# A change to a kernel

A Trainium2 kernel in Tile. Each change is traced through the code before it is run; then its result is given, and at the end why.

## The inputs

From the reference program:

~~~python
D_MODEL = 1024
BATCH = 1
SEQ = 512
DEPTH = 1
ATTN_HEADS = 8
KV_HEADS = 2
HEAD_DIM = 64
GQA_GROUP = ATTN_HEADS // KV_HEADS
ATTN_WIDTH = ATTN_HEADS * HEAD_DIM
KV_WIDTH = KV_HEADS * HEAD_DIM
WINDOW = 128
ATTN_BLOCK = 128
ROPE_DIM = HEAD_DIM // 4
ROPE_THETA = 500000.0
RNN_WIDTH = D_MODEL // 2
RNN_HEADS = 8
RNN_HEAD_DIM = RNN_WIDTH // RNN_HEADS
CONV_WIDTH = 4
LRU_C = 8.0
MIX_WIDTH = ATTN_WIDTH + RNN_WIDTH
IN_WIDTH = ATTN_WIDTH + 2 * KV_WIDTH + 2 * RNN_WIDTH
PEER_HEADS = 8
PEER_N_KEYS = 128
PEER_N_EXPERTS = PEER_N_KEYS * PEER_N_KEYS
PEER_HALF_DIM = 128
PEER_TOPK = 16
PEER_CHUNK = 128
ALPHA = (2.0 * DEPTH) ** 0.25
BETA = (8.0 * DEPTH) ** -0.25
EPS = 1e-5
kernel_name = "hymba_hawk_swa_sink_peer_deepnorm"
_first_inputs = setup_inputs
_narrow_inputs = setup_inputs
~~~

The reference program's inputs, by name, type and shape:

~~~text
x: float32 [1, 512, 1024]
w_in: float32 [1024, 1792]
b_in: float32 [1792]
attn_sinks: float32 [8]
conv_w: float32 [4, 512]
conv_b: float32 [512]
gate_a_w: float32 [8, 64, 64]
gate_a_b: float32 [512]
gate_x_w: float32 [8, 64, 64]
gate_x_b: float32 [512]
lru_lambda: float32 [512]
norm_attn_g: float32 [512]
norm_rnn_g: float32 [512]
w_out: float32 [1024, 1024]
b_out: float32 [1024]
ln1_g: float32 [1024]
ln1_b: float32 [1024]
peer_w_q: float32 [1024, 2048]
peer_keys_1: float32 [128, 128]
peer_keys_2: float32 [128, 128]
peer_u: float32 [16384, 1024]
peer_v: float32 [16384, 1024]
ln2_g: float32 [1024]
ln2_b: float32 [1024]
~~~

## The kernel

This version passes the check below.

~~~python
import math
from contextlib import ExitStack
import numpy as np
import concourse.bass as bass
import concourse.tile as tile
from concourse import mybir
F32 = mybir.dt.float32
F16 = mybir.dt.float16
BF16 = mybir.dt.bfloat16
I32 = mybir.dt.int32
U32 = mybir.dt.uint32
AF = mybir.ActivationFunctionType
OP = mybir.AluOpType
AX = mybir.AxisListType.X
P = 128
S = 512
D = 1024
NT = 4
DC = 8
HEADS = 8
TOPK = 16
NKEY = 128
NEXP = NKEY * NKEY
ALPHA = 2.0 ** 0.25
EPS = 1e-5
WS = 64.0
GS = 16.0
NEG = -1e30
NG = 1
NL = 5
ND = NT - NG
NTOK = ND * P
TCH = 16
XT = NT - 1
X = 32
XG = P // X
UT = NTOK - X
NCH = UT // TCH
XCH = X // TCH
NQ = 2
EG = 8
NW = 64
UT_BUFS = 1
U_HEAD = 10
U_HEAD2 = 16
Q_POOL = 0.75
OLA = 4
X0 = 4
XN = 1
RES = 2
U_POOL = 0.0
U_ALT_END = 64
K2_BUFS = 8
RAW_BUFS = 4
W_BUFS = 3
GR_BUFS = 3
C_U = 2.0
C_N = 0.87
PRE = 10
T2_BUFS = 18
ROWN = [16, 8, 5, 4, 3, 2, 2, 2] + [1] * 8
ROWO = [sum(ROWN[:i]) for i in range(TOPK)]
NCAND = sum(ROWN)
HH = HEADS // 2
YH = 6
UTP = 0
LKP = 0
UV = 2
C_CONVW, C_CONVB, C_GAB, C_GXB, C_LAM, C_NA, C_NR, C_BZ, C_L1G, C_L1B = \
    0, 16, 20, 24, 28, 32, 36, 40, 48, 56
NCOL = 64
R_QKV, R_SINK, R_BOUT, R_L1G, R_L1B, R_L2G, R_L2B = 0, 768, 776, 1800, 2824, 3848, 4872
NROW = 5896
def layout(inp):
    g = {k: np.asarray(v) for k, v in inp.items()}
    f = np.float32
    c = np.ascontiguousarray
    x = g["x"][0]
    w_in = g["w_in"]
    b_in = g["b_in"]
    qperm = np.array([(kv * 4 + gg) * 64 + d for gg in range(4) for kv in range(2) for d in range(64)])
    cols = np.concatenate([qperm, np.arange(512, 1792)])
    def blocks(w):
        n = w.shape[1] // P
        return c(w.reshape(DC, P, n, P).transpose(2, 1, 0, 3))
    def col(v):
        return v.reshape(-1, P).T
    rows = np.concatenate([qperm, np.arange(512, 1024)])
    ga = np.zeros((4, P, P), f)
    gx = np.zeros((4, P, P), f)
    for h in range(8):
        r = (h % 2) * 64
        ga[h // 2, r:r + 64, r:r + 64] = g["gate_a_w"][h]
        gx[h // 2, r:r + 64, r:r + 64] = g["gate_x_w"][h]
    colpack = np.concatenate([
        g["conv_w"].reshape(4, 4, P).transpose(2, 1, 0).reshape(P, 16),
        col(g["conv_b"]), col(g["gate_a_b"]), col(g["gate_x_b"]), col(g["lru_lambda"]),
        col(g["norm_attn_g"][qperm]), col(g["norm_rnn_g"]), col(b_in[768:]),
        col(g["ln1_g"]), col(g["ln1_b"])], axis=1)
    rowpack = np.concatenate([b_in[cols][:768], g["attn_sinks"], g["b_out"], g["ln1_g"], g["ln1_b"],
                              g["ln2_g"], g["ln2_b"]])
    pos = np.arange(S, dtype=f)
    inv = (f(500000.0) ** (-np.arange(0, 16, 2, dtype=f) / f(16))).astype(f)
    ang = (pos[:, None] * inv[None, :]).astype(f)
    rot = np.stack([np.cos(ang), np.sin(ang)], axis=1).astype(f)
    tabs = np.array([ROWO, [0] + ROWN[:-1], list(range(TOPK))], f)
    qi = np.arange(P)[:, None]
    ki = np.arange(2 * P)[None, :]
    diff = P + qi - ki
    mask = np.where((diff >= 0) & (diff < 128), 0.0, NEG).astype(f)
    u = g["peer_u"]
    v = g["peer_v"]
    return {
        "xT": c(x.T.reshape(DC, P, S).transpose(1, 0, 2)),
        "x": c(x),
        "w_in": blocks(w_in[:, cols]),
        "w_out": c(g["w_out"][rows].reshape(DC, P, D)),
        "w_q": blocks(g["peer_w_q"]),
        "keys": c(np.stack([g["peer_keys_1"].T, g["peer_keys_2"].T], axis=1)),
        "gates": c(np.concatenate([ga, gx]).transpose(1, 0, 2)),
        "cols": c(colpack),
        "rows": c(rowpack),
        "uT": c(u.reshape(NKEY, P, DC, P).transpose(0, 3, 2, 1)),
        "u": c(u),
        "v": c(v),
        "rot": c(rot.reshape(NT, P, 16).transpose(1, 0, 2)),
        "mask": mask,
        "ident": np.eye(P, dtype=f),
        "tabs": c(np.broadcast_to(np.repeat(tabs.reshape(-1), TOPK)[None], (P, 3 * TOPK * TOPK))),
        "iota": c(np.broadcast_to(np.repeat(np.arange(P), 4).astype(f)[None], (P, 4 * P))),
    }
def program(tc, nc, a, out, dbg=None, stop=None):
    ctx = ExitStack()
    with ctx:
        _program(ctx, tc, nc, a, out, dbg or {}, stop)
def _program(ctx, tc, nc, a, out, dbg, stop):
    V, A, G, T = nc.vector, nc.scalar, nc.gpsimd, nc.tensor
    cp = ctx.enter_context(tc.tile_pool(name="cp", bufs=1))
    ps = ctx.enter_context(tc.tile_pool(name="ps", bufs=1, space=bass.MemoryType.PSUM))
    dr = ctx.enter_context(tc.tile_pool(name="dr", bufs=1, space=bass.MemoryType.DRAM))
    PB = {"u": 2, "v": 6}
    TORDER = list(range(NG, NT)) + list(range(NG))
    uid = [0]
    def mk(pool, shape, dt, tag, bufs):
        uid[0] += 1
        return pool.tile(shape, dt, name=f"{tag}_{uid[0]}", tag=tag, bufs=bufs)
    def bank(tag="v"):
        return mk(ps, [P, 512], F32, "ps" + tag, PB[tag])
    def const(shape, dt, name):
        return mk(cp, shape, dt, name, 1)
    def rowb(off, n):
        t = a["rows"]
        return bass.AP(tensor=t.tensor, offset=t.offset + off, ap=[[0, P], [1, n]])
    def dump(name, ap):
        if name in dbg:
            nc.sync.dma_start(dbg[name], ap)
    cols = const([P, NCOL], F32, "cols")
    ident = const([P, P], F32, "ident")
    keys = const([P, 2, P], F32, "keys")
    hh = const([P, DC, S], F16, "hh")
    hl = const([P, DC, S], F16, "hl")
    ahd = [mk(dr, [P, D], F32, f"ahd{t}", 1) for t in range(NT)]
    ah = {}
    ones = const([P, 1], F32, "ones")
    V.memset(ones, 1.0)
    def col(i):
        return cols[:, i:i + 1]
    def split(raw, hi, lo, pool=False):
        if pool:
            A.activation(raw, raw, AF.Copy, scale=WS)
            A.activation(hi, raw, AF.Copy)
            G.tensor_tensor(lo, raw, hi, op=OP.subtract)
        else:
            A.activation(hi, raw, AF.Copy, scale=WS)
            V.scalar_tensor_tensor(lo, raw, WS, hi, op0=OP.mult, op1=OP.subtract)
    def mm3(o, lh, ll, rh, rl, c, first, last):
        T.matmul(o, lh, rh, start=first, stop=False)
        T.matmul(o, lh, rl, start=False, stop=False)
        T.matmul(o, ll, rh, start=False, stop=last)
    def rsqrt(pool, v, tag):
        n = v.shape[1]
        y = mk(pool, [P, n], F32, tag + "y", 2)
        w = mk(pool, [P, n], F32, tag + "w", 2)
        hv = mk(pool, [P, n], F32, tag + "h", 2)
        V.tensor_scalar(w.bitcast(I32), v.bitcast(I32), 1, None, op0=OP.arith_shift_right)
        V.tensor_scalar(y.bitcast(I32), w.bitcast(I32), -1.0, float(0x5f3759df), op0=OP.mult, op1=OP.add)
        V.tensor_scalar(hv, v, -0.5, None, op0=OP.mult)
        for _ in range(3):
            V.tensor_tensor(w, y, y, op=OP.mult)
            V.tensor_tensor(w, w, hv, op=OP.mult)
            V.scalar_tensor_tensor(y, w, 1.5, y, op0=OP.add, op1=OP.mult)
        return y
    def layer_stats(pool, src, tag):
        st = mk(pool, [P, 2, 6], F32, tag + "st", 2)
        for i in range(2):
            V.bn_stats(st[:, i], src[:, i * 512:(i + 1) * 512])
        mv = mk(pool, [P, 2], F32, tag + "mv", 2)
        V.bn_aggr(mv, st)
        ve = mk(pool, [P, 1], F32, tag + "ve", 2)
        V.tensor_scalar(ve, mv[:, 1:2], EPS, None, op0=OP.add)
        return mv, rsqrt(pool, ve, tag)
    rp = ctx.enter_context(tc.tile_pool(name="rp", bufs=1))
    def raw4():
        return mk(rp, [P, 1024], F32, "raw", RAW_BUFS)
    def whl():
        h_ = mk(rp, [P, DC, P], F16, "wh", W_BUFS)
        l_ = mk(rp, [P, DC, P], F16, "wl", W_BUFS)
        return h_, l_
    T0 = NG * P
    W = []
    nu = [0]
    nact = [0]
    ncol = [0]
    vdone = [0]
    def u_mm(cut=(0, UT)):
        b = nu[0]
        nu[0] += 1
        r = raw4().rearrange("p (c e) -> p c e", c=DC)
        nc.sync.dma_start(r, a["uT"][b])
        wh, wl = whl()
        with tc.high_priority():
            split(r, wh, wl, b < U_ALT_END and int((b + 1) * U_POOL) > int(b * U_POOL))
        o = bank("v" if UV and 2 <= b < NW - 4 and b % UV == 0 else "u")[:, :UT]
        for c0, c1 in zip(cut, cut[1:]):
            for c in range(DC):
                mm3(o[:, c0:c1], wh[:, c], wl[:, c], hh[:, c, T0 + c0:T0 + c1], hl[:, c, T0 + c0:T0 + c1], c,
                    c == 0, c == DC - 1)
        return b, o
    def u_act(b, o):
        w, n = W[0][:, b % NW], min(ncol[0], UT) if b < NW else 0
        if n:
            tmp = mk(gp, [P, UT], F32, "utmp", UT_BUFS)
            A.activation(tmp[:, :n], o[:, :n], AF.Gelu_apprx_tanh, scale=1.0 / WS)
            (G if UTP else V).tensor_tensor(w[:, :n], w[:, :n], tmp[:, :n], op=OP.mult)
        if n < UT:
            A.activation(w[:, n:], o[:, n:], AF.Gelu_apprx_tanh, scale=1.0 / WS)
        nact[0] = b + 1
    def u_block():
        if nu[0] < min(NKEY, NW + vdone[0]):
            u_act(*u_mm())
    mix = ExitStack()
    mp = mix.enter_context(tc.tile_pool(name="mp", bufs=1))
    gw = mk(mp, [P, 8, P], F32, "gw", 1)
    rowq = mk(mp, [P, 776], F32, "rowq", 1)
    rot = mk(mp, [P, NT, 16], F32, "rot", 1)
    maskf = mk(mp, [P, 256], F32, "maskf", 1)
    maskb = mk(mp, [P, 256], BF16, "maskb", 1)
    identb = mk(mp, [P, P], BF16, "identb", 1)
    xh = mk(mp, [P, DC, S], F16, "xh", 1)
    xl = mk(mp, [P, DC, S], F16, "xl", 1)
    mh = mk(mp, [P, DC, S], F16, "mh", 1)
    ml = mk(mp, [P, DC, S], F16, "ml", 1)
    def t2():
        return mk(mp, [P, S], F32, "t2", T2_BUFS)
    def wblock(i):
        r = raw4().rearrange("p (c e) -> p c e", c=DC)
        nc.sync.dma_start(r, a["w_in"][i])
        return r
    zw = {}
    def zprep(i):
        r = wblock(i)
        wh, wl = whl()
        split(r, wh, wl)
        zw[i] = wh, wl
    def zblock(i):
        wh, wl = zw.pop(i)
        o = bank()
        for c in range(DC):
            mm3(o, wh[:, c], wl[:, c], xh[:, c], xl[:, c], c, c == 0, c == DC - 1)
        return o
    def xchunk(i):
        r = t2()
        nc.sync.dma_start(r, a["xT"][:, i])
        A.activation(xh[:, i], r, AF.Copy)
        V.tensor_tensor(xl[:, i], r, xh[:, i], op=OP.subtract)
    r6 = raw4().rearrange("p (c e) -> p c e", c=DC)
    zw[6] = whl()
    for k in range(2):
        ks = slice(4 * k, 4 * k + 4)
        nc.sync.dma_start(r6[:, ks], a["w_in"][6, :, ks])
        split(r6[:, ks], zw[6][0][:, ks], zw[6][1][:, ks])
        for i in range(4 * k, 4 * k + 4):
            xchunk(i)
    nc.sync.dma_start(cols, a["cols"])
    zprep(7)
    nc.sync.dma_start(gw, a["gates"])
    lam = cols[:, C_LAM:C_LAM + 4]
    sm = [mk(mp, [P, 4], F32, f"sp{i}", 1) for i in range(5)]
    V.tensor_scalar(sm[0], lam, -1.0, None, op0=OP.mult)
    V.tensor_tensor(sm[1], sm[0], lam, op=OP.min)
    A.activation(sm[1], sm[1], AF.Exp)
    V.tensor_scalar(sm[2], sm[1], 2.0, None, op0=OP.add)
    V.reciprocal(sm[2], sm[2])
    V.tensor_tensor(sm[1], sm[1], sm[2], op=OP.mult)
    V.tensor_tensor(sm[2], sm[1], sm[1], op=OP.mult)
    V.tensor_scalar(sm[3], sm[2], 1.0 / 17, 1.0 / 15, op0=OP.mult, op1=OP.add)
    for k in (13, 11, 9, 7, 5, 3, 1):
        V.tensor_tensor(sm[3], sm[3], sm[2], op=OP.mult)
        V.tensor_scalar(sm[3], sm[3], 1.0 / k, None, op0=OP.add)
    V.tensor_tensor(sm[3], sm[3], sm[1], op=OP.mult)
    V.tensor_scalar(sm[4], sm[0], 0.0, 4.0, op0=OP.max, op1=OP.mult)
    cc = mk(mp, [P, 4], F32, "cc", 1)
    V.scalar_tensor_tensor(cc, sm[3], 8.0, sm[4], op0=OP.mult, op1=OP.add)
    cch = mk(mp, [P, 4], F32, "cch", 1)
    V.tensor_scalar(cch, cc, 0.5, None, op0=OP.mult)
    ccn = mk(mp, [P, 4], F32, "ccn", 1)
    V.tensor_scalar(ccn, cc, -1.0, None, op0=OP.mult)
    hb = mk(mp, [P, 8], F32, "hb", 1)
    V.tensor_scalar(hb, cols[:, C_GAB:C_GAB + 8], 0.5, None, op0=OP.mult)
    XC, REC, HREC = {}, {}, {}
    def conv(c, o):
        xp = mk(mp, [P, S + 4], F32, "xp", 2)
        G.memset(xp[:, 0:3], 0.0)
        A.activation(xp[:, 3:3 + S], o, AF.Identity, scale=1.0 / WS, bias=col(C_BZ + c))
        xc = t2()
        w0 = C_CONVW + 4 * c
        V.tensor_scalar(xc, xp[:, 0:S], col(w0), col(C_CONVB + c), op0=OP.mult, op1=OP.add)
        for j in range(1, 4):
            V.scalar_tensor_tensor(xc, xp[:, j:j + S], col(w0 + j), xc, op0=OP.mult, op1=OP.add)
        XC[c] = xc
    def rgates(c):
        xc = XC[c]
        pr = bank()
        T.matmul(pr, gw[:, c], xc, start=True, stop=True)
        pi = bank()
        T.matmul(pi, gw[:, 4 + c], xc, start=True, stop=True)
        tr = t2()
        A.activation(tr, pr, AF.Tanh, scale=0.5, bias=hb[:, c:c + 1])
        ti = t2()
        A.activation(ti, pi, AF.Tanh, scale=0.5, bias=hb[:, 4 + c:5 + c])
        th = t2()
        A.activation(th, tr, AF.Tanh, scale=cch[:, c:c + 1], bias=cch[:, c:c + 1])
        A.activation(tr, tr, AF.Exp, scale=ccn[:, c:c + 1], bias=ccn[:, c:c + 1])
        V.tensor_scalar(tr, tr, 1.0, None, op0=OP.add)
        q = t2()
        V.scalar_tensor_tensor(q, th, 1.0, tr, op0=OP.add, op1=OP.mult)
        V.scalar_tensor_tensor(tr, q, 4.0, tr, op0=OP.subtract, op1=OP.mult)
        V.scalar_tensor_tensor(ti, ti, 1.0, xc, op0=OP.add, op1=OP.mult)
        G.tensor_tensor(ti, ti, tr, op=OP.mult)
        A.activation(tr, tr, AF.Identity, scale=-0.5, bias=mone)
        REC[c] = th, ti, tr
    mone = mk(mp, [P, 1], F32, "mone", 1)
    V.memset(mone, -1.0)
    def recur(c):
        th, ti, ra = REC[c]
        A.activation(th, th, AF.Sqrt, scale=1.0 / 16)
        V.scalar_tensor_tensor(ti, ti, -1.0, th, op0=OP.mult, op1=OP.mult)
        V.tensor_tensor_scan(th, ra, ti, 0.0, op0=OP.mult, op1=OP.add)
        HREC[c] = th
    wqh = mk(mp, [P, DC, 1024], F16, "woh", 1)
    wql = mk(mp, [P, DC, 1024], F16, "wol", 1)
    qT = mk(mp, [P, 4, S], F32, "qT", 1)
    kT = mk(mp, [P, S], F32, "kT", 1)
    zv = [mk(mp, [P, 768], F32, "z", 4) for _ in range(NT)]
    def qk_prep(i):
        r = wblock(i)
        split(r, wqh[:, :, i * P:(i + 1) * P], wql[:, :, i * P:(i + 1) * P])
    def qkv(t):
        ts = slice(t * P, (t + 1) * P)
        o1 = bank()
        o2 = bank()
        for i, (o, sl) in enumerate(((o1, slice(0, 512)), (o2[:, :256], slice(512, 768)))):
            for c in range(DC):
                f, l = c == 0, c == DC - 1
                T.matmul(o, xh[:, c, ts], wqh[:, c, sl], start=f, stop=False)
                T.matmul(o, xh[:, c, ts], wql[:, c, sl], start=False, stop=False)
                T.matmul(o, xl[:, c, ts], wqh[:, c, sl], start=False, stop=l)
        z = zv[t]
        V.scalar_tensor_tensor(z[:, :512], o1, 1.0 / WS, rowq[:, :512], op0=OP.mult, op1=OP.add)
        V.scalar_tensor_tensor(z[:, 512:], o2[:, :256], 1.0 / WS, rowq[:, 512:768], op0=OP.mult, op1=OP.add)
        zz = z[:, :640].rearrange("p (h d) -> p h d", d=64)
        ta, tb = zz[:, :, 0:8], zz[:, :, 8:16]
        cb = rot[:, t, None, 0:8].to_broadcast([P, 10, 8])
        sb = rot[:, t, None, 8:16].to_broadcast([P, 10, 8])
        w = [mk(mp, [P, 10, 8], F32, f"rw{i}", 1) for i in range(4)]
        V.tensor_tensor(w[0], ta, cb, op=OP.mult)
        V.tensor_tensor(w[1], tb, sb, op=OP.mult)
        V.tensor_tensor(w[2], tb, cb, op=OP.mult)
        V.tensor_tensor(w[3], ta, sb, op=OP.mult)
        V.tensor_tensor(ta, w[0], w[1], op=OP.subtract)
        V.tensor_tensor(tb, w[2], w[3], op=OP.add)
    def qk_T(t):
        ts = slice(t * P, (t + 1) * P)
        z = zv[t]
        tq = bank()
        for g in range(4):
            T.transpose(tq[:, g * P:(g + 1) * P], z[:, g * P:(g + 1) * P], ident)
        tk = bank()
        T.transpose(tk[:, :P], z[:, 512:640], ident)
        A.activation(kT[:, ts], tk[:, :P], AF.Copy)
        A.activation(qT[:, :, ts], tq.rearrange("p (g t) -> p g t", g=4), AF.Copy)
    ssp = mk(ps, [P, 512], F32, "psu", PB["u"])
    PT, PP, LAST = {}, {}, {}
    def att_scores(b, kv):
        lo = 64 * kv
        nk = 2 if b else 1
        W = nk * P
        k0 = (b - 1) * P if b else 0
        per = 2 if b else 4
        sc = []
        for g0 in range(0, 4, per):
            o = bank()
            for g in range(g0, g0 + per):
                oo = o[:, (g - g0) * W:(g - g0 + 1) * W]
                T.matmul(oo, qT[lo:lo + 64, g, b * P:(b + 1) * P], kT[lo:lo + 64, k0:k0 + W],
                         start=True, stop=False)
                T.matmul(oo, identb, maskb[:, 256 - W:], start=False, stop=True)
            sc.append(o)
        m = mk(mp, [P, 4], F32, "am", 2)
        for i, o in enumerate(sc):
            V.tensor_reduce(m[:, i * per:(i + 1) * per], o.rearrange("p (g k) -> p g k", g=per), axis=AX, op=OP.max)
        sk = rowq[:, R_SINK + 4 * kv:R_SINK + 4 * kv + 4]
        V.scalar_tensor_tensor(m, m, 0.125, sk, op0=OP.mult, op1=OP.max)
        nm = mk(mp, [P, 4], F32, "anm", 2)
        V.tensor_scalar(nm, m, -1.0, None, op0=OP.mult)
        es = mk(mp, [P, 4], F32, "aes", 2)
        V.tensor_tensor(es, sk, m, op=OP.subtract)
        A.activation(es, es, AF.Exp)
        pp = [t2().rearrange("p (g k) -> p g k", g=2) for _ in range(2)]
        p = [pp[g // 2][:, g % 2] for g in range(4)]
        den = mk(mp, [P, 4], F32, "aden", 2)
        for g in range(4):
            aa = A.activation(p[g][:, :W], sc[g // per][:, (g % per) * W:(g % per + 1) * W], AF.Exp, scale=0.125,
                         bias=nm[:, g:g + 1], accum_out=den[:, g:g + 1])
        V.tensor_tensor(den, den, es, op=OP.add)
        V.reciprocal(den, den)
        for g in range(4):
            va = V.tensor_scalar(p[g][:, :W], p[g][:, :W], den[:, g:g + 1], None, op0=OP.mult)
        PP[b, kv] = p, nk
        LAST[b, kv] = aa.ins, va.ins
    def att_T(b, kv):
        p, nk = PP.pop((b, kv))
        pts = []
        for kb in range(nk):
            o = bank()
            for g in range(4):
                T.transpose(o[:, g * P:(g + 1) * P], p[g][:, kb * P:(kb + 1) * P], ident)
            pt = t2()
            if kb == 0:
                A.activation(pt, o, AF.Copy)
            else:
                V.tensor_copy(pt, o)
            pts.append(pt)
        PT[b, kv] = pts
    ssq = mk(mp, [P, NT, 2], F32, "ssq", 1)
    def att_out(b):
        po = bank()
        for kv in range(2):
            pts = PT.pop((b, kv))
            for i, pt in enumerate(pts):
                vb = b - len(pts) + 1 + i
                T.matmul(po[64 * kv:64 * kv + 64, :], zv[vb][:, 640 + 64 * kv:704 + 64 * kv], pt,
                         start=(i == 0), stop=(i == len(pts) - 1))
        oT = t2()
        A.activation(oT, po, AF.Copy)
        sq = t2()
        G.tensor_tensor(sq, oT, oT, op=OP.mult)
        og = t2().rearrange("p (g t) -> p g t", g=4)
        G.tensor_tensor(og, oT.rearrange("p (g t) -> p g t", g=4),
                        cols[:, C_NA:C_NA + 4, None].to_broadcast([P, 4, P]), op=OP.mult)
        s_ = slice(b * P, (b + 1) * P)
        A.activation(mh[:, 0:4, s_], og, AF.Copy)
        V.tensor_tensor(ml[:, 0:4, s_], og, mh[:, 0:4, s_], op=OP.subtract)
        return sq
    def att_ssq(b, sq):
        for g in range(4):
            T.matmul(ssp[:, 8 * b + g:8 * b + g + 1], sq[:, g * P:(g + 1) * P], ones, start=True, stop=True)
    def rnn_out(c, o):
        gl = t2()
        A.activation(gl, o, AF.Gelu_apprx_tanh, scale=1.0 / WS, bias=col(C_BZ + 4 + c))
        rn = t2()
        G.tensor_tensor(rn, HREC[c], gl, op=OP.mult)
        sq = t2()
        G.tensor_tensor(sq, rn, rn, op=OP.mult)
        V.tensor_scalar(mh[:, 4 + c], rn, col(C_NR + c), None, op0=OP.mult)
        V.scalar_tensor_tensor(ml[:, 4 + c], rn, col(C_NR + c), mh[:, 4 + c], op0=OP.mult, op1=OP.subtract)
        return sq
    def rnn_ssq(c, sq):
        for t in range(NT):
            T.matmul(ssp[:, 8 * t + 4 + c:8 * t + 5 + c], sq[:, t * P:(t + 1) * P], ones, start=True, stop=True)
    zc = {}
    zc[6] = zblock(6)
    conv(0, zc[6])
    nc.sync.dma_start(ident, a["ident"])
    nc.sync.dma_start(rowq, rowb(0, 776))
    nc.sync.dma_start(rot, a["rot"])
    nc.sync.dma_start(maskf, a["mask"])
    zprep(8)
    zc[7] = zblock(7)
    conv(1, zc[7])
    zprep(9)
    zc[8] = zblock(8)
    conv(2, zc[8])
    rgates(0)
    for i in range(6):
        qk_prep(i)
    zc[9] = zblock(9)
    conv(3, zc[9])
    rgates(1)
    V.tensor_copy(maskb, maskf)
    V.tensor_copy(identb, ident)
    qkv(0)
    rgates(2)
    qkv(1)
    qk_T(0)
    rgates(3)
    zprep(10)
    qkv(2)
    qk_T(1)
    for c in range(4):
        recur(c)
    att_scores(0, 0)
    att_scores(0, 1)
    qkv(3)
    qk_T(2)
    att_T(0, 0)
    att_scores(1, 0)
    att_T(0, 1)
    att_scores(1, 1)
    zc[10] = zblock(10)
    zprep(11)
    qk_T(3)
    s0 = att_out(0)
    att_T(1, 0)
    att_scores(2, 0)
    att_T(1, 1)
    att_ssq(0, s0)
    att_scores(2, 1)
    zc[11] = zblock(11)
    zprep(12)
    s1 = att_out(1)
    att_T(2, 0)
    att_scores(3, 0)
    att_T(2, 1)
    att_ssq(1, s1)
    att_scores(3, 1)
    zc[12] = zblock(12)
    zprep(13)
    s2 = att_out(2)
    att_T(3, 0)
    att_T(3, 1)
    zc[13] = zblock(13)
    att_ssq(2, s2)
    s3 = att_out(3)
    sqr = [rnn_out(c, zc[10 + c]) for c in range(4)]
    att_ssq(3, s3)
    for c in range(4):
        rnn_ssq(c, sqr[c])
    nc.sync.dma_start(keys, a["keys"])
    V.tensor_reduce(ssq.rearrange("p t k -> p (t k)"), ssp[:, :8 * NT].rearrange("p (a g) -> p a g", g=4), axis=AX,
                    op=OP.add)
    V.tensor_scalar(ssq, ssq, 1.0 / 512, EPS, op0=OP.mult, op1=OP.add)
    rs = rsqrt(mp, ssq.rearrange("p t k -> p (t k)"), "rms")
    V.tensor_scalar(rs, rs, 1.0 / WS, None, op0=OP.mult)
    dump("mh", mh)
    dump("rs", rs)
    woh = mk(mp, [P, DC, D], F16, "woh", 1)
    wol = mk(mp, [P, DC, D], F16, "wol", 1)
    bout = mk(mp, [P, D], F32, "bout", 1)
    nc.sync.dma_start(bout, rowb(R_BOUT, D))
    for c in range(DC):
        r = raw4()
        nc.sync.dma_start(r, a["w_out"][c])
        ia, iv = LAST[2 + c // 4, c // 2 % 2]
        with tc.issue_after(ia), tc.issue_after(iv):
            split(r, woh[:, c], wol[:, c])
    HAT = {}
    ag = mk(mp, [P, D], F32, "ag", 1)
    ab = mk(mp, [P, D], F32, "ab", 1)
    for r, off in ((ag, R_L1G), (ab, R_L1B)):
        nc.sync.dma_start(r, rowb(off, D))
        A.activation(r, r, AF.Copy, scale=ALPHA)
    XA = {}
    def proj(t, part):
        ts = slice(t * P, (t + 1) * P)
        if part == 0:
            XA[t] = raw4()
            nc.sync.dma_start(XA[t], a["x"][ts])
            A.activation(XA[t], XA[t], AF.Copy, scale=ALPHA)
            G.tensor_tensor(XA[t], XA[t], bout, op=OP.add)
        xa = XA[t]
        oo = [bank(), bank()]
        for hf in range(2):
            sl = slice(hf * 512, hf * 512 + 512)
            for c in range(4 * part, 4 * part + 4):
                f, l = c == 4 * part, c == 4 * part + 3
                T.matmul(oo[hf], mh[:, c, ts], woh[:, c, sl], start=f, stop=False)
                T.matmul(oo[hf], mh[:, c, ts], wol[:, c, sl], start=False, stop=False)
                T.matmul(oo[hf], ml[:, c, ts], woh[:, c, sl], start=False, stop=l)
        for hf in range(2):
            sl = slice(hf * 512, hf * 512 + 512)
            V.scalar_tensor_tensor(xa[:, sl], oo[hf], rs[:, 2 * t + part:2 * t + part + 1], xa[:, sl],
                                   op0=OP.mult, op1=OP.add)
        if part == 0:
            return
        mv, ri = layer_stats(mp, xa, "ln1")
        hat = mk(mp, [P, D], F32, "hat", 2)
        V.tensor_scalar(hat, xa, mv[:, 0:1], ri, op0=OP.subtract, op1=OP.mult)
        HAT[t] = hat
    def transposed(t):
        ts = slice(t * P, (t + 1) * P)
        for hf in range(2):
            o = bank()
            for c in range(4):
                T.transpose(o[:, c * P:(c + 1) * P], HAT[t][:, (4 * hf + c) * P:(4 * hf + c + 1) * P], ident)
            ht = t2().rearrange("p (c t) -> p c t", c=4)
            for c in range(4):
                cg = 4 * hf + c
                A.activation(ht[:, c], o[:, c * P:(c + 1) * P], AF.Identity, scale=col(C_L1G + cg),
                             bias=col(C_L1B + cg))
            hs = slice(4 * hf, 4 * hf + 4)
            A.activation(hh[:, hs, ts], ht, AF.Copy)
            V.tensor_tensor(hl[:, hs, ts], ht, hh[:, hs, ts], op=OP.subtract)
        hat = HAT[t]
        G.tensor_tensor(hat, hat, ag, op=OP.mult)
        G.tensor_tensor(hat, hat, ab, op=OP.add)
        nc.sync.dma_start(ahd[t], hat)
    ta, tb, tc_, td = TORDER
    proj(ta, 0)
    proj(ta, 1)
    proj(tb, 0)
    proj(tb, 1)
    proj(tc_, 0)
    transposed(ta)
    proj(tc_, 1)
    transposed(tb)
    proj(td, 0)
    proj(td, 1)
    transposed(tc_)
    head = [u_mm((0, 2 * P, UT)), u_mm()]
    transposed(td)
    mix.close()
    if stop == "mixer":
        return
    pp = ctx.enter_context(tc.tile_pool(name="pp", bufs=1))
    W.append(mk(pp, [P, NW, UT], F32, "act", 1))
    def gathered(table, idx):
        r = mk(pp, [P, D], F32, "gr", GR_BUFS)
        G.indirect_dma_start(out=r, out_offset=None, in_=table,
                             in_offset=bass.IndirectOffsetOnAxis(ap=idx, axis=0))
        return r
    gp_ctx = ExitStack()
    ga_ = gp_ctx.enter_context(tc.tile_pool(name="ga", bufs=1))
    gp = gp_ctx.enter_context(tc.tile_pool(name="gp", bufs=1))
    iota = mk(gp, [P, NKEY, 4], F16, "iota", 1)
    iof = raw4()
    nc.sync.dma_start(iof[:, :512], a["iota"])
    V.tensor_copy(iota, iof[:, :512].rearrange("p (k r) -> p k r", r=4))
    tabf = raw4()
    nc.sync.dma_start(tabf[:, :3 * TOPK * TOPK], a["tabs"])
    tabs = mk(ga_, [P, 3, 1, TOPK, TOPK], F16, "tabs", 1)
    V.tensor_copy(tabs, tabf[:, :3 * TOPK * TOPK].rearrange("p (a b r k) -> p a b r k", a=3, b=1, k=TOPK))
    VV = [mk(ga_, [P, HEADS, 2, TOPK], F32, f"vv{t}", 1) for t in range(NT)]
    II = [mk(ga_, [P, HEADS, 2, TOPK], U32, f"ii{t}", 1) for t in range(NT)]
    def top16(jobs, rest):
        ws = []
        for vals, idx, src in jobs:
            V.max(vals[:, 0:8], src)
        for vals, idx, src in jobs:
            V.max_index(idx[:, 0:8], vals[:, 0:8], src)
        for vals, idx, src in jobs:
            w = rest(len(ws), src)
            V.match_replace(w, vals[:, 0:8], src, NEG * 1e8)
            ws.append(w)
        for (vals, idx, src), w in zip(jobs, ws):
            V.max(vals[:, 8:16], w)
        for (vals, idx, src), w in zip(jobs, ws):
            V.max_index(idx[:, 8:16], vals[:, 8:16], w)
    QT = {}
    def query(i):
        r = raw4().rearrange("p (c e) -> p c e", c=DC)
        nc.sync.dma_start(r, a["w_q"][i])
        wh, wl = whl()
        split(r, wh, wl, int((i + 1) * Q_POOL) > int(i * Q_POOL))
        o = bank()
        for sl in (slice(T0, S), slice(0, T0)) if i == 0 else (slice(0, S),):
            for c in range(DC):
                mm3(o[:, sl], wh[:, c], wl[:, c], hh[:, c, sl], hl[:, c, sl], c, c == 0, c == DC - 1)
        qt = mk(gp, [P, S], F32, "k2", K2_BUFS)
        A.activation(qt, o, AF.Copy, scale=1.0 / WS)
        QT[i] = qt
    def scores(i):
        hd, side = divmod(i, 2)
        qt = QT.pop(i)
        o = bank()
        for t in range(NT):
            T.matmul(o[:, t * P:(t + 1) * P], qt[:, t * P:(t + 1) * P], keys[:, side], start=True, stop=True)
        sc = mk(gp, [P, NT, NKEY], F32, "k2", K2_BUFS)
        A.activation(sc, o.rearrange("p (t k) -> p t k", t=NT), AF.Copy)
        top16([(VV[t][:, hd, side], II[t][:, hd, side], sc[:, t]) for t in TORDER],
              lambda i, src, w=mk(gp, [P, NT, NKEY], F32, "k2", K2_BUFS): w[:, i])
    EI = {}
    GATE = {}
    EX = {}
    OH = {}
    first = {}
    def over(ap):
        return ap.to_broadcast([P, HH, TOPK, TOPK])
    def experts(t):
        sc = mk(ga_, [P, HEADS, TOPK], F32, "esc", 2)
        es = [mk(ga_, [P, HEADS, TOPK], F16, f"es{i}", 2) for i in range(2)]
        for h0 in range(0, HEADS, HH):
            hs = slice(h0, h0 + HH)
            vv = VV[t][:, hs]
            fi = mk(ga_, [P, HH, 2, TOPK], F16, "fi", 2)
            V.tensor_copy(fi, II[t][:, hs])
            d1 = mk(ga_, [P, HH, TOPK], F16, "d1", 2)
            V.tensor_copy(d1[:, :, 0:1], fi[:, :, 0, 0:1])
            V.tensor_tensor(d1[:, :, 1:], fi[:, :, 0, 1:], fi[:, :, 0, :TOPK - 1], op=OP.subtract)
            cand = mk(ga_, [P, HH, NCAND], F32, "cand", 2)
            for i in range(8):
                n = ROWN[i]
                V.tensor_tensor(cand[:, :, ROWO[i]:ROWO[i] + n], vv[:, :, 1, :n],
                                vv[:, :, 0, i:i + 1].to_broadcast([P, HH, n]), op=OP.add)
            V.tensor_tensor(cand[:, :, ROWO[8]:], vv[:, :, 0, 8:16],
                            vv[:, :, 1, 0:1].to_broadcast([P, HH, 8]), op=OP.add)
            pos = mk(ga_, [P, HH, TOPK], U32, "pos", 2)
            yield
            for h in range(0, HH, 2):
                top16([(sc[:, h0 + i], pos[:, i], cand[:, i]) for i in (h, h + 1)],
                  lambda i, src: mk(ga_, [P, NCAND], F32, "mr2", 2))
                yield
            pj = mk(ga_, [P, HH, TOPK], F16, "pj", 2)
            V.tensor_copy(pj, pos)
            ge = mk(ga_, [P, HH, TOPK, TOPK], F16, "ge", 1)
            pr = mk(ga_, [P, HH, TOPK, TOPK], F16, "pr", 1)
            def rowsum(dst):
                for n in (8, 4, 2):
                    V.tensor_tensor(pr[:, :, :n], pr[:, :, :n], pr[:, :, n:2 * n], op=OP.add)
                V.tensor_tensor(dst, pr[:, :, 0], pr[:, :, 1], op=OP.add)
            V.tensor_tensor(ge, over(pj[:, :, None, :]), over(tabs[:, 0]), op=OP.is_ge)
            E = G if LKP and t not in first else V
            E.tensor_tensor(pr, ge, over(d1[:, :, :, None]), op=OP.mult)
            rowsum(es[0][:, hs])
            yield
            V.tensor_tensor(pr, ge, over(tabs[:, 1]), op=OP.mult)
            rowsum(es[1][:, hs])
            V.tensor_tensor(pj, pj, es[1][:, hs], op=OP.subtract)
            yield
            V.tensor_tensor(ge, over(pj[:, :, None, :]), over(tabs[:, 2]), op=OP.is_equal)
            E.tensor_tensor(pr, ge, over(fi[:, :, 1, :, None]), op=OP.mult)
            rowsum(es[1][:, hs])
            yield
        m = mk(ga_, [P, HEADS], F32, "gm", 2)
        V.tensor_copy(m, sc[:, :, 0])
        V.tensor_tensor(sc, sc, m[:, :, None].to_broadcast([P, HEADS, TOPK]), op=OP.subtract)
        A.activation(sc, sc, AF.Exp)
        V.tensor_reduce(m, sc, axis=AX, op=OP.add)
        V.reciprocal(m, m)
        pool = gp if t >= NG else pp
        gate = mk(pool, [P, HEADS * TOPK], F32, f"gate{min(t, NG)}", 1 if t < NG else 2)
        V.tensor_tensor(gate.rearrange("p (h k) -> p h k", h=HEADS), sc,
                        m[:, :, None].to_broadcast([P, HEADS, TOPK]), op=OP.mult)
        if t < NG or t == XT:
            ei = mk(pool, [P, HEADS * TOPK], I32, "ei", 1)
            V.scalar_tensor_tensor(ei.rearrange("p (h k) -> p h k", h=HEADS), es[0], float(NKEY), es[1],
                                   op0=OP.mult, op1=OP.add)
            EI[t] = ei
        if t >= NG:
            ex = mk(ga_, [P, 2, P], F32, "ex", 2)
            for i in range(2):
                V.tensor_copy(ex[:, i], es[i].rearrange("p h k -> p (h k)"))
            EX[t] = ex[:, 0], ex[:, 1]
        GATE[t] = gate
        dump(f"gate{t}", gate)
    cut = [q * NCH // NQ for q in range(NQ + 1)]
    gscr = [mk(dr, [cut[q + 1] - cut[q], P, NKEY - NW, TCH], F32, f"gs{q}", 1) for q in range(NQ)]
    gscx = mk(dr, [XCH, P, NKEY, TCH], F32, "gsx", 1)
    def gate_cols(gh, gl, glf, src, c0, c1):
        gT = mk(gp, [P, P], F32, "gT", 1)
        V.tensor_scalar(gT[:, c0:c1], src, GS, None, op0=OP.mult)
        V.tensor_copy(gh[:, c0:c1], gT[:, c0:c1])
        V.tensor_tensor(glf[:, c0:c1], gT[:, c0:c1], gh[:, c0:c1], op=OP.subtract)
        V.tensor_copy(gl[:, c0:c1], glf[:, c0:c1])
    def gate_prep(t):
        o = bank()
        for k, src in enumerate((*EX[t], GATE[t])):
            T.transpose(o[:, k * P:(k + 1) * P], src, ident)
        eT = mk(gp, [P, 2, P], F16, "eT", 3)
        V.tensor_copy(eT, o[:, :2 * P].rearrange("p (k t) -> p k t", k=2))
        gh = mk(gp, [P, P], F16, "gh", 3)
        gl = mk(gp, [P, P], F16, "gl2", 3)
        n = P - X if t == XT else P
        glf = mk(gp, [P, P], F32, "glf", 3)
        gate_cols(gh, gl, glf, o[:, 2 * P:2 * P + n], 0, n)
        OH[t] = eT, gh, gl, glf
    XS = {}
    def x_prep():
        xi = mk(gp, [P, X], I32, "xi", 1)
        gx = mk(gp, [P, P], F32, "gx", 1)
        ahx = mk(gp, [P, D], F32, "ahx", 1)
        nc.sync.dma_start(gx[0:X], GATE[XT][P - X:P])
        for g in range(XG):
            gs = slice(g * X, (g + 1) * X)
            nc.sync.dma_start(xi[gs], EI[XT][P - X:P, gs])
            nc.sync.dma_start(ahx[gs], ahd[XT][P - X:P])
        XS.update(xi=xi, gx=gx, ahx=ahx, hx=mk(gp, [P, X], F32, "hx", 1), n=0)
    def x_gather(n):
        for j in range(XS["n"], min(X, n)):
            r = gathered(a["u"], XS["xi"][:, j:j + 1])
            V.scalar_tensor_tensor(r, r, 1.0 / ALPHA, XS["ahx"], op0=OP.mult, op1=OP.mult,
                                   accum_out=XS["hx"][:, j:j + 1])
            XS["n"] = j + 1
    def x_gates():
        hg = mk(gp, [P, P], F32, "hg", 1)
        for g in range(XG):
            gs = slice(g * X, (g + 1) * X)
            nc.sync.dma_start(hg[0:X, gs], XS["hx"][gs])
        gx = XS["gx"]
        A.activation(hg[0:X], hg[0:X], AF.Gelu_apprx_tanh)
        V.tensor_tensor(gx[0:X], gx[0:X], hg[0:X], op=OP.mult)
        o = bank()
        T.transpose(o[:, 0:X], gx[0:X], ident[0:X, 0:X])
        gate_cols(*OH[XT][1:], o[:, 0:X], P - X, P)
    NB = 8
    last = [None]
    sh = [P, NB // 4, NKEY, 4]
    def onehots(t, t0):
        eT, gh, gl, glf = OH[t]
        def tok(ap, g0=0):
            q = ap[:, t0 + 4 * g0:t0 + NB].rearrange("p (g r) -> p g r", r=4)[:, :, None, :]
            return q.to_broadcast([P, NB // 4 - g0, NKEY, 4])
        iob = iota[:, None].to_broadcast(sh)
        oa, ob, oh, ol = [mk(gp, sh, F16, "k2", K2_BUFS) for _ in range(4)]
        V.tensor_tensor(oa, iob, tok(eT[:, 0]), op=OP.is_equal)
        V.tensor_tensor(ob, iob, tok(eT[:, 1]), op=OP.is_equal)
        for i in range(OLA):
            q = (slice(None), i // 4, slice(None), i % 4)
            A.activation(ol[q], oa[q], AF.Copy, scale=glf[:, t0 + i:t0 + i + 1])
        last[0] = V.tensor_tensor(oh, oa, tok(gh), op=OP.mult)
        V.tensor_tensor(ol[:, OLA // 4:], oa[:, OLA // 4:], tok(gl, OLA // 4), op=OP.mult)
        return ob, oh, ol
    GST = {}
    def gate_mm(col0, ob, oh, ol):
        for g in range(NB // 4):
            c = col0 + 4 * g
            o = bank()
            for r in range(4):
                oo = o[:, r * P:(r + 1) * P]
                T.matmul(oo, ob[:, g, :, r], oh[:, g, :, r], start=True, stop=False)
                T.matmul(oo, ob[:, g, :, r], ol[:, g, :, r], start=False, stop=True)
            o = o.rearrange("p (r e) -> p r e", r=4)
            ch, q = divmod(c, TCH)
            if q == 0:
                GST[1] = mk(gp, [P, max(NW, NKEY - NW), TCH], F32, "gst", 2)
                if c >= UT:
                    GST[0] = mk(gp, [P, max(NW, NKEY - NW), TCH], F32, "gst", 2)
            def part(ap):
                return ap.rearrange("p e r -> p r e")
            A.activation(part(GST[1][:, :NKEY - NW, q:q + 4]), o[:, :, NW:], AF.Copy)
            if c < UT:
                na = min(nact[0], NW)
                wc = W[0][:, :, c:c + 4]
                V.tensor_tensor(part(wc[:, :na]), part(wc[:, :na]), o[:, :, :na], op=OP.mult)
                if na < NW:
                    A.activation(part(wc[:, na:]), o[:, :, na:NW], AF.Copy)
                ncol[0] = c + 4
            else:
                A.activation(part(GST[0][:, :NW, q:q + 4]), o[:, :, :NW], AF.Copy)
            if q == TCH - 4:
                if c < UT:
                    i = max(i for i in range(NQ) if cut[i] <= ch)
                    nc.sync.dma_start(gscr[i][ch - cut[i]], GST[1][:, :NKEY - NW])
                else:
                    nc.sync.dma_start(gscx[ch - NCH, :, :NW], GST[0][:, :NW])
                    nc.sync.dma_start(gscx[ch - NCH, :, NW:], GST[1][:, :NKEY - NW])
    def steps(gen, n):
        for _ in range(n):
            if next(gen, 1):
                return
    gact, gacc = {}, {}
    def gather_u(t, j):
        r = gathered(a["u"], EI[t][:, j:j + 1])
        V.scalar_tensor_tensor(r, r, 1.0 / ALPHA, ah[t], op0=OP.mult, op1=OP.mult, accum_out=gact[t][:, j:j + 1])
    def gather_v(t, j):
        if j == 0:
            A.activation(gact[t], gact[t], AF.Gelu_apprx_tanh)
            V.tensor_tensor(gact[t], gact[t], GATE[t], op=OP.mult)
        r = gathered(a["v"], EI[t][:, j:j + 1])
        if j == 0:
            V.tensor_scalar(gacc[t], r, gact[t][:, 0:1], None, op0=OP.mult)
        else:
            V.scalar_tensor_tensor(gacc[t], r, gact[t][:, j:j + 1], gacc[t], op0=OP.mult, op1=OP.add)
    def gathers(n0, n1):
        for n in range(n0, n1):
            t, j = divmod(n, 2 * P)
            if j < P:
                gather_u(t, j)
            else:
                gather_v(t, j - P)
    order = TORDER
    first.update({t: experts(t) for t in (XT, order[0])})
    for q in head:
        u_act(*q)
    for i in range(2 * HEADS):
        query(i)
        if i:
            scores(i - 1)
        if HEADS <= i < HEADS + YH:
            for t in first:
                next(first[t])
    scores(2 * HEADS - 1)
    for t, n in ((XT, U_HEAD), (order[0], U_HEAD2)):
        while not next(first[t], 1):
            if nu[0] < n:
                u_block()
        u_block()
        gate_prep(t)
        if t == XT:
            x_prep()
    u_block()
    SPT = P // NB
    NS = ND * SPT
    pend = onehots(order[0], 0)
    for s in range(NS):
        i, k = divmod(s, SPT)
        if k == 0:
            gen = experts((order[1], order[ND])[i]) if i < 2 else iter(())
        with tc.issue_after(last[0].ins):
            steps(gen, 99 if k == SPT - 2 else 1)
        if k == SPT - 1 and i == 0:
            gate_prep(order[1])
        if s == NS - X // NB - 2:
            x_gather(X)
            x_gates()
        nxt = onehots(order[(s + 1) // SPT], (s + 1) % SPT * NB) if s + 1 < NS else None
        x_gather((s - X0 + 1) * XN)
        if nu[0] < NW - RES:
            u_block()
        gate_mm(s * NB, *pend)
        pend = nxt
    while nu[0] < NW:
        u_block()
    gp_ctx.close()
    da = ctx.enter_context(tc.tile_pool(name="da", bufs=1))
    dp = ctx.enter_context(tc.tile_pool(name="dp", bufs=1))
    for t in range(NG):
        ah[t] = mk(dp, [P, D], F32, f"ah{t}", 1)
        nc.sync.dma_start(ah[t], ahd[t])
        gact[t] = mk(dp, [P, P], F32, f"gact{t}", 1)
        gacc[t] = mk(dp, [P, D], F32, f"gacc{t}", 1)
    acc = [[bank() for _ in range(2)] for _ in range(ND)]
    late = []
    def vblock(t, b, vh, vl, w_h, w_l, hfs=(0, 1)):
        f, l = b == 0, b == NKEY - 1
        tt = slice(t * P, (t + 1) * P)
        for vv in (vh, vl):
            for hf in hfs:
                T.matmul(acc[t][hf], w_h[:, tt], vv[:, hf * 512:hf * 512 + 512], start=f and vv is vh, stop=False)
        for hf in hfs:
            T.matmul(acc[t][hf], w_l[:, tt], vh[:, hf * 512:hf * 512 + 512], start=False, stop=l)
    gsb = None
    NU = nu[0]
    cost = [C_U] * (NKEY - NU) + [C_N] * NU
    run = 0.0
    tot = sum(cost) - 6.0
    pre = PRE * NG
    def gload(dst, e0, q):
        n = min(EG, NKEY - e0)
        nc.sync.dma_start(dst[:, cut[q]:cut[q + 1], :n],
                          gscr[q][:, :, e0 - NW:e0 - NW + n].rearrange("c p e t -> p c e t"))
    def xload(e0):
        r = mk(da, [P, XCH, EG, TCH], F32, "gxb", 2)
        nc.sync.dma_start(r, gscx[:, :, e0:e0 + EG].rearrange("c p e t -> p c e t"))
        return r
    gxn = xload(0)
    gsn = {}
    gathers(0, pre)
    gdone = pre
    for b in range(NKEY):
        while nu[0] <= b:
            u_block()
        w = W[0][:, b % NW]
        g, k = divmod(b - NW, EG)
        if k == 0 and g >= 0:
            gsb = gsn.pop(b)
        e0 = NW + (g + 1) * EG
        if NW <= e0 < NKEY and 1 <= k <= NQ:
            if k == 1:
                gsn[e0] = mk(da, [P, NCH, EG, TCH], F32, "gsb", 2)
            gload(gsn[e0], e0, k - 1)
        if b % EG == 0:
            gxb = gxn
        if b % EG == EG - 3 and b + EG < NKEY + EG - 3:
            gxn = xload(b - b % EG + EG)
        spare = nu[0] == NKEY and b % 2
        rv = raw4() if spare else mk(dp, [P, D], F32, "rv", 2)
        nc.sync.dma_start(rv, a["v"][b * P:(b + 1) * P])
        if spare:
            vh, vl = [q.rearrange("p c e -> p (c e)") for q in whl()]
        else:
            vh = mk(dp, [P, D], F16, "vh", 2)
            vl = mk(dp, [P, D], F16, "vl", 2)
        A.activation(vh, rv, AF.Copy)
        vs = V.tensor_tensor(vl, rv, vh, op=OP.subtract)
        if b >= NW:
            wc = w.rearrange("p (c t) -> p c t", t=TCH)
            V.tensor_tensor(wc, wc, gsb[:, :, k], op=OP.mult)
        w_h = mk(dp, [P, NTOK], F16, "w_h", NL)
        A.activation(w_h[:, :UT], w, AF.Copy)
        w_l = mk(dp, [P, NTOK], F16, "w_l", NL)
        V.tensor_tensor(w_l[:, :UT], w, w_h[:, :UT], op=OP.subtract)
        wx = [q[:, UT:].rearrange("p (c t) -> p c t", t=TCH) for q in (w_h, w_l)]
        A.activation(wx[0], gxb[:, :, b % EG], AF.Copy)
        V.tensor_tensor(wx[1], gxb[:, :, b % EG], wx[0], op=OP.subtract)
        vdone[0] = b + 1
        if b == NKEY - NL:
            l2g = mk(pp, [P, D], F32, "gr", GR_BUFS)
            nc.sync.dma_start(l2g, rowb(R_L2G, D))
            l2b = mk(pp, [P, D], F32, "gr", GR_BUFS)
            nc.sync.dma_start(l2b, rowb(R_L2B, D))
            res = {}
            for t in range(NG, NT):
                y = raw4()
                nc.sync.dma_start(y, ahd[t])
                res[t] = y
        if b < NKEY - NL:
            for t in range(ND):
                vblock(t, b, vh, vl, w_h, w_l)
        else:
            late.append((b, vh, vl, w_h, w_l))
        if b >= 1:
            u_block()
        run += cost[b]
        want = min(2 * P * NG, pre + math.ceil((2 * P * NG - pre) * run / tot))
        with tc.issue_after(vs.ins):
            gathers(gdone, want)
        gdone = want
    for t in range(ND - 1):
        for q in late:
            vblock(t, *q)
    for hf in range(2):
        for q in late:
            vblock(ND - 1, *q, hfs=(hf,))
    def finish(t):
        if t < NG:
            y = gacc[t]
            V.tensor_tensor(y, ah[t], gacc[t], op=OP.add)
        else:
            y = res[t]
            for hf in range(2):
                sl = slice(hf * 512, hf * 512 + 512)
                V.scalar_tensor_tensor(y[:, sl], acc[t - NG][hf], 1.0 / GS, y[:, sl], op0=OP.mult, op1=OP.add)
        mv, ri = layer_stats(pp, y, "ln2")
        if t == NT - 1:
            for hf in range(2):
                sl = slice(hf * 512, hf * 512 + 512)
                V.scalar_tensor_tensor(y[:, sl], y[:, sl], mv[:, 0:1], l2g[:, sl], op0=OP.subtract, op1=OP.mult)
                V.scalar_tensor_tensor(y[:, sl], y[:, sl], ri, l2b[:, sl], op0=OP.mult, op1=OP.add)
                (nc.sync, nc.scalar)[hf].dma_start(out[t * P:(t + 1) * P, sl], y[:, sl])
            return
        nm = mk(pp, [P, 1], F32, "ln2nm", 2)
        V.scalar_tensor_tensor(nm, mv[:, 0:1], -1.0, ri, op0=OP.mult, op1=OP.mult)
        A.activation(y, y, AF.Identity, scale=ri, bias=nm)
        V.tensor_tensor(y, y, l2g, op=OP.mult)
        G.tensor_tensor(y, y, l2b, op=OP.add)
        nc.sync.dma_start(out[t * P:(t + 1) * P], y)
    for t in range(NT):
        finish(t)
def kernel(**inputs):
    import concourse.bacc as _bacc
    from concourse.bass_utils import run_bass_kernel_spmd as _run
    arrays = layout(inputs)
    nc = _bacc.Bacc("TRN2", target_bir_lowering=False, num_devices=1)
    args = {k: nc.dram_tensor(k, v.shape, mybir.dt.from_np(v.dtype), kind="ExternalInput").ap()
            for k, v in arrays.items()}
    out = nc.dram_tensor("out", (S, D), F32, kind="ExternalOutput").ap()
    with tile.TileContext(nc, schedule_with_timeline_sim=True) as tc:
        program(tc, nc, args, out)
    r = _run(nc, [arrays], core_ids=[0])
    return r.results[0]["out"].reshape(1, S, D)
~~~

## The check

Each version is built for the chip and then run in the instruction-level simulator with its race detector on. The run must end, and the outputs must be finite and agree with the reference within bounds. A version can fail by a data race, a semaphore race, a deadlock, NaN or inf, wrong values, a read of memory that it has not written, or a refusal by the build. The simulator fills memory that was never written with NaN and refuses most reads of bytes that still belong to an earlier tile. Tile gives a tile its slot at its first write; tiles of one tag take their slots in the order in which the code first writes them, while other ready work may be reordered; a deadlock over slots is found when the kernel is built.

## Change 1, to the kernel above

~~~diff
--- before.py
+++ after.py
@@ -44,7 +44,6 @@
 U_HEAD = 10
 U_HEAD2 = 16
 Q_POOL = 0.75
-OLA = 4
 X0 = 4
 XN = 1
 RES = 2
@@ -62,9 +61,8 @@
 ROWO = [sum(ROWN[:i]) for i in range(TOPK)]
 NCAND = sum(ROWN)
 HH = HEADS // 2
-YH = 6
+YH = 4
 UTP = 0
-LKP = 0
 UV = 2
 C_CONVW, C_CONVB, C_GAB, C_GXB, C_LAM, C_NA, C_NR, C_BZ, C_L1G, C_L1B = \
     0, 16, 20, 24, 28, 32, 36, 40, 48, 56
@@ -696,6 +694,10 @@
     first = {}
     def over(ap):
         return ap.to_broadcast([P, HH, TOPK, TOPK])
+    def spread(ap):
+        q = mk(ga_, [P, HH, TOPK, TOPK], F16, "bx", 1)
+        A.activation(q, over(ap), AF.Copy)
+        return q
     def experts(t):
         sc = mk(ga_, [P, HEADS, TOPK], F32, "esc", 2)
         es = [mk(ga_, [P, HEADS, TOPK], F16, f"es{i}", 2) for i in range(2)]
@@ -728,17 +730,21 @@
                 for n in (8, 4, 2):
                     V.tensor_tensor(pr[:, :, :n], pr[:, :, :n], pr[:, :, n:2 * n], op=OP.add)
                 V.tensor_tensor(dst, pr[:, :, 0], pr[:, :, 1], op=OP.add)
+            fine = h0 or t not in first
+            bx = spread(d1[:, :, :, None])
             V.tensor_tensor(ge, over(pj[:, :, None, :]), over(tabs[:, 0]), op=OP.is_ge)
-            E = G if LKP and t not in first else V
-            E.tensor_tensor(pr, ge, over(d1[:, :, :, None]), op=OP.mult)
-            rowsum(es[0][:, hs])
-            yield
             V.tensor_tensor(pr, ge, over(tabs[:, 1]), op=OP.mult)
             rowsum(es[1][:, hs])
             V.tensor_tensor(pj, pj, es[1][:, hs], op=OP.subtract)
-            yield
+            if fine:
+                yield
+            V.tensor_tensor(pr, ge, bx, op=OP.mult)
+            bx = spread(fi[:, :, 1, :, None])
+            rowsum(es[0][:, hs])
             V.tensor_tensor(ge, over(pj[:, :, None, :]), over(tabs[:, 2]), op=OP.is_equal)
-            E.tensor_tensor(pr, ge, over(fi[:, :, 1, :, None]), op=OP.mult)
+            if fine:
+                yield
+            V.tensor_tensor(pr, ge, bx, op=OP.mult)
             rowsum(es[1][:, hs])
             yield
         m = mk(ga_, [P, HEADS], F32, "gm", 2)
@@ -766,12 +772,11 @@
     cut = [q * NCH // NQ for q in range(NQ + 1)]
     gscr = [mk(dr, [cut[q + 1] - cut[q], P, NKEY - NW, TCH], F32, f"gs{q}", 1) for q in range(NQ)]
     gscx = mk(dr, [XCH, P, NKEY, TCH], F32, "gsx", 1)
-    def gate_cols(gh, gl, glf, src, c0, c1):
+    def gate_cols(gh, glf, src, c0, c1):
         gT = mk(gp, [P, P], F32, "gT", 1)
         V.tensor_scalar(gT[:, c0:c1], src, GS, None, op0=OP.mult)
         V.tensor_copy(gh[:, c0:c1], gT[:, c0:c1])
         V.tensor_tensor(glf[:, c0:c1], gT[:, c0:c1], gh[:, c0:c1], op=OP.subtract)
-        V.tensor_copy(gl[:, c0:c1], glf[:, c0:c1])
     def gate_prep(t):
         o = bank()
         for k, src in enumerate((*EX[t], GATE[t])):
@@ -779,11 +784,10 @@
         eT = mk(gp, [P, 2, P], F16, "eT", 3)
         V.tensor_copy(eT, o[:, :2 * P].rearrange("p (k t) -> p k t", k=2))
         gh = mk(gp, [P, P], F16, "gh", 3)
-        gl = mk(gp, [P, P], F16, "gl2", 3)
         n = P - X if t == XT else P
         glf = mk(gp, [P, P], F32, "glf", 3)
-        gate_cols(gh, gl, glf, o[:, 2 * P:2 * P + n], 0, n)
-        OH[t] = eT, gh, gl, glf
+        gate_cols(gh, glf, o[:, 2 * P:2 * P + n], 0, n)
+        OH[t] = eT, gh, glf
     XS = {}
     def x_prep():
         xi = mk(gp, [P, X], I32, "xi", 1)
@@ -816,19 +820,17 @@
     last = [None]
     sh = [P, NB // 4, NKEY, 4]
     def onehots(t, t0):
-        eT, gh, gl, glf = OH[t]
-        def tok(ap, g0=0):
-            q = ap[:, t0 + 4 * g0:t0 + NB].rearrange("p (g r) -> p g r", r=4)[:, :, None, :]
-            return q.to_broadcast([P, NB // 4 - g0, NKEY, 4])
+        eT, gh, glf = OH[t]
+        def tok(ap):
+            return ap[:, t0:t0 + NB].rearrange("p (g r) -> p g r", r=4)[:, :, None, :].to_broadcast(sh)
         iob = iota[:, None].to_broadcast(sh)
         oa, ob, oh, ol = [mk(gp, sh, F16, "k2", K2_BUFS) for _ in range(4)]
         V.tensor_tensor(oa, iob, tok(eT[:, 0]), op=OP.is_equal)
         V.tensor_tensor(ob, iob, tok(eT[:, 1]), op=OP.is_equal)
-        for i in range(OLA):
+        for i in range(NB):
             q = (slice(None), i // 4, slice(None), i % 4)
             A.activation(ol[q], oa[q], AF.Copy, scale=glf[:, t0 + i:t0 + i + 1])
         last[0] = V.tensor_tensor(oh, oa, tok(gh), op=OP.mult)
-        V.tensor_tensor(ol[:, OLA // 4:], oa[:, OLA // 4:], tok(gl, OLA // 4), op=OP.mult)
         return ob, oh, ol
     GST = {}
     def gate_mm(col0, ob, oh, ol):
@@ -917,7 +919,7 @@
         if k == 0:
             gen = experts((order[1], order[ND])[i]) if i < 2 else iter(())
         with tc.issue_after(last[0].ins):
-            steps(gen, 99 if k == SPT - 2 else 1)
+            steps(gen, 99 if k == SPT - 4 else 2 if k < 4 else 1)
         if k == SPT - 1 and i == 0:
             gate_prep(order[1])
         if s == NS - X // NB - 2:
~~~

### Trace

**Step 1. The hunks in order.**
- Constants: `OLA` and `LKP` go, and `YH` drops from 6 to 4.
- `spread`: new tile, tag "bx" in `ga_`, shape [P,4,16,16] F16, bufs 1, written by a ScalarE Copy of a broadcast operand.
- `experts`: the table arithmetic is reordered, two products read `bx`, and two yields depend on `fine`.
- `gate_cols` and `gate_prep`: the F16 tile "gl2" is removed and `OH[t]` becomes a triple.
- `onehots`: all of `ol` now comes from ScalarE, scaled by `glf`. The VectorE product with `gl` is gone.
- Main loop: generator steps become 2 for k<4, 99 at k=12, otherwise 1.

**Step 2. Removed names.** Is anything still reading `OLA`, `LKP`, `E`, `gl` or the `g0` argument? `OLA` was used only in `onehots`. `E` was used in two products, and both are now `V.`. `gate_cols(*OH[XT][1:], o[:, 0:X], P - X, P)` unpacks (gh, glf) followed by three arguments, which matches `(gh, glf, src, c0, c1)`. `gate_prep` passes the same five, and `onehots` unpacks three. Nothing dangles.

**Step 3. Yield count against YH.** `first` holds t=3 and t=1 before any generator body runs. For h0=0, `fine = h0 or t not in first` is False. The yields are one after `cand`, two from top16 (h=0,2) and one at the end, so 4. The loop calls `next` at i=8,9,10,11, which is four times, so each generator rests at the end of its first half. Does the first call have its scores? At i=8, `scores(7)` precedes it, so heads 0 to 3 (sides 0 to 7) are complete in `VV` and `II`. The second half (heads 4 to 7) first runs after `scores(2 * HEADS - 1)`. With YH left at 6, `vv` for head 4 would have been read too early; 4 matches exactly.

For h0=4, `fine` is 4, which is truthy: 1+2+1+1+1 = 6 yields, then exhaustion. The old second half also had 6, so the `u_block` calls in the `while` loop keep their number.

**Step 4. Main loop stepping.** `experts(2)` and `experts(0)` are not in `first`, so each has 12 yields and needs 13 calls of `next`. k=0..3 give 8 calls, k=4..8 give 5, and the generator is done at k=8. Later calls return 1 and `steps` returns. k=12 requests 99 and returns on the first. `gate_prep(order[1])` comes at k=15 with i=0, after `EX[2]` and `GATE[2]` are set. For i=2 the generator is empty.

**Step 5. Arithmetic of the reordered block.** `ge` = (pj >= row offset). `pr = ge*tabs[1]`, `rowsum(es[1])`, then `pj -= es[1]`. Does the d1 product still see the first `ge`? Yes: `V.tensor_tensor(pr, ge, bx, op=OP.mult)` comes before `ge` is overwritten by the is_equal. `pr` is refilled only after the previous `rowsum` has consumed it. `es[0]` receives the d1 sum. The final `es[1]` receives sum(is_equal * fi side 1), replacing the temporary after `pj` has read it. The second `spread` rebinds `bx` before `rowsum(es[0])`, but `pr` is already formed and `rowsum` does not read `bx`. Values match the old ones: indices 0..127 and their differences are exact in F16, and the Trainium skill's ScalarE page describes FP32 internal computation with a plain copy available there.

**Step 6. Operand legality of `spread`.** `d1[:, :, :, None]` broadcasts to [P,4,16,16] with free steps 16, 1, 0. `fi[:, :, 1, :, None]` has steps 32, 1, 0 at offset 16. The partition dimension steps one row and three free dimensions remain, which fits a 4-D pattern. Both ends are in SBUF and the output is a dense F16 tile. No reduction or accumulator output is involved.

**Step 7. The one slot of "bx".** Could a live `bx` block another generator's `bx`? In the interleaved part (h0=0, t=3 and t=1) both lives sit between the last top16 yield and the closing yield, with no yield inside. In the h0=4 part, both `bx` lives span a yield, but the `while` loop finishes t=3 before resuming t=1, and `u_block` takes no `bx`. Inside one block, tile 2's write waits for the VectorE product that reads tile 1, which is earlier in program order. Tile 3 waits likewise for tile 2's reader. Under `tc.issue_after(last[0].ins)` the edge binds only VectorE instructions, and that instruction was traced earlier. No cycle forms. `ge` and `pr`, also bufs 1, lose the interleaved lifetimes they had.

**Step 8. Coverage of `ol`.** `range(NB)` gives i=0..7, so indices (0,0..3) and (1,0..3) cover [2,128,4] completely. Scales are `glf[:, t0+i]`, at most column 127. Who writes columns 96..127 of XT? `x_gates` does, at s = 48-4-2 = 42. In that trip the next onehots is for s=43, t0=88, columns 88..95, which `gate_prep` wrote (0..95). Column 96 is first read by the onehots traced at s=43. The write is therefore earlier, and it is to the same tile, so the dependency is tracked. The old product used `gl`, the F16 rounding of `glf`; multiplying a 0/1 by F32 `glf` and storing F16 gives the same number.

**Step 9. "k2" slots.** oa, ob, then ol, then oh are first written, the same order as before. Each call takes 4 of 8. `pend` holds three and the next call four, so 7 are live at most plus a released oa. The last reader of `oa` remains a traced instruction before `gate_mm`.

**Step 10. Space, in bytes per partition.** `bx` adds 2048 and gl2 gives back 768, net +1280. Sum with 32-byte rounding:
- cp: 256+512+1024+8192+8192+32 = 18208.
- rp: 16384+6144+6144 = 28672.
- pp: 90112 (act) + 12288 (gr) + 1024 (gate0, ei) + 512 (ln2 tiles) = 103936.
- ga: 1536+4096+4096+1024+1024+512+256+1600+512+448+256+2048+2048+64+2048 = 21568, plus 2048 = 23616.
- gp: 1024+1408+16384+1024+512+512+1536+768+1536+128+512+4096+128+512+8192 = 38272.

The total is 212704. The skill's SBUF page puts trn2 at 224 KiB less 16 KiB scratch, about 212,800. The margin is about 100 bytes. It fits, though a further small reservation by the builder could eat it; the printed lines show none.

**Step 11. Engine neighbours.** The added ScalarE copies read `d1` and `fi`, VectorE outputs, and feed VectorE products. All are tile accesses whose semaphores are generated. `fi` and `d1` have two slots, and each half's last reader is now the spread or an earlier product, all traced before the next half allocates. PSUM use is unchanged: gate_prep and x_gates still take one bank each.

**Step 12. Weighing.** No ordering, value or coverage fault appears. The riskiest new access is the "bx" tile across yields, closed by `fine = h0 or t not in first` together with YH = 4. The remaining doubt is the space margin of about 100 bytes, which would show as a build refusal. The forecast is a pass.

Verdict before the run: it passes the check (chance of passing: 88 in 100).

### Result

The version passed the check.

## Why change 1 passed

A near version deadlocked:

~~~text
DeadlockException: Deadlock detected!
Tile ge_495_2782 (needed by I-2784, InstTensorTensor from kernel.py::734) is waiting for a slot of tag 'ge' of pool 'ga' (bufs=1); all of that tag's slots are held by ge_491_2770.
Tile bx_493_2778 (needed by I-2779, InstActivation from kernel.py::699) is waiting for a slot of tag 'bx' of pool 'ga' (bufs=1); all of that tag's slots are held by bx_457_2532.
Tile fi_533_3091 (needed by I-3092, InstTensorCopy from kernel.py::708) is waiting for a slot of tag 'fi' of pool 'ga' (bufs=2); all of that tag's slots are held by fi_445_2495, fi_453_2516.
[cut]
~~~

From that version to this one:

~~~diff
--- before.py
+++ after.py
@@ -62,5 +62,5 @@
 NCAND = sum(ROWN)
 HH = HEADS // 2
-YH = 6
+YH = 4
 UTP = 0
 UV = 2
@@ -718,5 +718,4 @@
                             vv[:, :, 1, 0:1].to_broadcast([P, HH, 8]), op=OP.add)
             pos = mk(ga_, [P, HH, TOPK], U32, "pos", 2)
-            bx = spread(d1[:, :, :, None])
             yield
             for h in range(0, HH, 2):
@@ -732,14 +731,18 @@
                     V.tensor_tensor(pr[:, :, :n], pr[:, :, :n], pr[:, :, n:2 * n], op=OP.add)
                 V.tensor_tensor(dst, pr[:, :, 0], pr[:, :, 1], op=OP.add)
+            fine = h0 or t not in first
+            bx = spread(d1[:, :, :, None])
             V.tensor_tensor(ge, over(pj[:, :, None, :]), over(tabs[:, 0]), op=OP.is_ge)
-            V.tensor_tensor(pr, ge, bx, op=OP.mult)
-            rowsum(es[0][:, hs])
-            bx = spread(fi[:, :, 1, :, None])
-            yield
             V.tensor_tensor(pr, ge, over(tabs[:, 1]), op=OP.mult)
             rowsum(es[1][:, hs])
             V.tensor_tensor(pj, pj, es[1][:, hs], op=OP.subtract)
-            yield
+            if fine:
+                yield
+            V.tensor_tensor(pr, ge, bx, op=OP.mult)
+            bx = spread(fi[:, :, 1, :, None])
+            rowsum(es[0][:, hs])
             V.tensor_tensor(ge, over(pj[:, :, None, :]), over(tabs[:, 2]), op=OP.is_equal)
+            if fine:
+                yield
             V.tensor_tensor(pr, ge, bx, op=OP.mult)
             rowsum(es[1][:, hs])
~~~

The weakest place is the single-slot pair "bx" and "ge" in `ga_`, while the generators for t=3 and t=1 take turns. In the passing version `fine = h0 or t not in first` is false in both first halves. Each therefore runs both spreads and all three products without a yield, so no single-slot life crosses to the other generator. `YH = 4` matches the four yields left there.

The near version shows what this prevents. `bx = spread(d1[:, :, :, None])` stood before the first yield, so both generators had asked for "bx" early. Counting `mk` calls, bx_457 is t=1's first spread, ge_491 and bx_493 belong to t=3, and ge_495 belongs to t=1. The message then closes a ring. bx_493 waits for bx_457, whose reader is t=1's product. That product needs ge_495, which waits for ge_491. That slot stays held until t=3's last product, which reads bx_493. The fi wait is downstream.

The deciding rule is the build's: tiles of one tag take slots in code order, and a slot frees only after its last reader. The owners of the tiles follow from the code; the message prints only the waits and holders. In the kernel before the change "ge" and "pr" did cross yields, but without "bx" t=3 could finish without t=1.

On a chip. No chip run of this version is shown, and a pass in the simulator leaves that open.

The trace in hindsight. The forecast was right. Step 7 decided it: with no yield inside, the interleaved "bx" lives cannot overlap. Two side claims are false. Step 3, "`vv` for head 4 would have been read too early": a fifth call comes at i=12, after `scores(11)`, so heads 0 to 5 are complete and heads 6 and 7 are missing. Step 11, "the spread or an earlier product": no product reads `fi` or `d1` now, so the spread is the last reader of each. The space sum of step 10 recounts to 212704, with about 100 bytes left, and the successful build settles that doubt. No step rested on left-out lines.

To carry over. When a new single-slot tile joins another single-slot tag in generators that are stepped in turn, list which lives cross a yield and check that neither generator needs, while holding one slot, the slot that the other holds.
